# A change to a kernel

A Trainium2 kernel in raw Bass. Each change is traced through the code before it is run; then its result is given, and at the end why.

## The inputs

From the reference program:

~~~python
D_MODEL = 2048
BATCH = 1
SEQ = 256
DEPTH = 1
RMS_EPS = 1e-6
ROPE_THETA = 10000.0
MIX_WIDTH = D_MODEL
HG_WIDTH = MIX_WIDTH // 2
HG_DK = 128
HG_DV = 128
HG_HEADS = HG_WIDTH // HG_DV
HG_CHUNK = 64
NSA_WIDTH = MIX_WIDTH - HG_WIDTH
NSA_DH = 64
NSA_HEADS = NSA_WIDTH // NSA_DH
NSA_KV = 2
NSA_REP = NSA_HEADS // NSA_KV
CMP_LEN = 32
CMP_STRIDE = 16
CMP_HIDDEN = 256
SEL_LEN = 64
SEL_TOP = 16
WINDOW = 512
Q_BLOCK = 128
MEM_LEN = 256
X_HEADS = 4
X_DH = 128
D_FF = ((8 * D_MODEL // 3) + 255) // 256 * 256
IN_SIZES = (HG_HEADS * HG_DK, HG_HEADS * HG_DK, HG_WIDTH, HG_WIDTH,
            NSA_WIDTH,
            NSA_KV * NSA_DH, NSA_KV * NSA_DH,
            NSA_KV * NSA_DH, NSA_KV * NSA_DH,
            NSA_KV * NSA_DH, NSA_KV * NSA_DH,
            NSA_HEADS * 3)
D_IN = sum(IN_SIZES)
kernel_name = "hybrid_hgrn2_nsa_macaron_layer"
~~~

The reference program's inputs, by name, type and shape:

~~~text
x: float32 [1, 256, 2048]
mem: float32 [1, 256, 2048]
positions: int32 [1, 256]
ffn1_norm: float32 [1, 2048]
ffn1_w_gate: float32 [1, 2048, 5632]
ffn1_w_up: float32 [1, 2048, 5632]
ffn1_w_down: float32 [1, 5632, 2048]
mix_norm: float32 [1, 2048]
w_in: float32 [1, 2048, 5936]
hgrn_lb_logits: float32 [2, 1024]
hgrn_out_norm: float32 [1, 1024]
nsa_cmp_pe: float32 [1, 32, 64]
nsa_cmp_k_w1: float32 [1, 2048, 256]
nsa_cmp_k_w2: float32 [1, 256, 64]
nsa_cmp_v_w1: float32 [1, 2048, 256]
nsa_cmp_v_w2: float32 [1, 256, 64]
w_out: float32 [1, 2048, 2048]
xattn_norm: float32 [1, 2048]
mem_norm: float32 [1, 2048]
xattn_wq: float32 [1, 2048, 512]
xattn_wk: float32 [1, 2048, 512]
xattn_wv: float32 [1, 2048, 512]
xattn_wo: float32 [1, 512, 2048]
ffn2_norm: float32 [1, 2048]
ffn2_w_gate: float32 [1, 2048, 5632]
ffn2_w_up: float32 [1, 2048, 5632]
ffn2_w_down: float32 [1, 5632, 2048]
final_norm: float32 [2048]
~~~

## The kernel

This version passes the check below. Parts that the changes do not touch are left out, as marked.

~~~python
from contextlib import ExitStack
import concourse.bass as bass
from concourse import mybir
P = 128
F32 = mybir.dt.float32
F32R = mybir.dt.float32r
I32 = mybir.dt.int32
U8 = mybir.dt.uint8
ALU = mybir.AluOpType
ACT = mybir.ActivationFunctionType
AX_X = mybir.AxisListType.X
D = 2048
SEQ = 256
NT = SEQ // P
MEM = 256
EPS = 1e-6
D_FF = 5632
HG_HEADS, HG_D = 8, 128
HG_W = HG_HEADS * HG_D
NSA_HEADS, NSA_KV, DH = 16, 2, 64
REP = NSA_HEADS // NSA_KV
CMP_LEN, CMP_STRIDE, CMP_HIDDEN = 32, 16, 256
N_CMP = (SEQ - CMP_LEN) // CMP_STRIDE + 1
CPAD = 16
X_HEADS, X_DH = 4, 128
D_IN = 4 * HG_W + NSA_HEADS * DH + 6 * NSA_KV * DH + NSA_HEADS * 3
C_NSA = 4 * HG_W
C_KV = NSA_HEADS * DH
C_GATE = C_KV + 6 * NSA_KV * DH
W_NSA = C_GATE + NSA_HEADS * 3
W_Z = (W_NSA + 63) // 64 * 64
NEG = -1e30
TWO_PI = 6.283185307179586
PI_A = 6.28125
PI_B = 0.00193500518798828125
PI_C = TWO_PI - PI_A - PI_B
ROUND = 12582912.0
NW = 512
KT_U = 2
SLOTS = 4
KD = D // P
KF = D_FF // P
U_G = KD // KT_U
U_D = KF // KT_U
FF_CHUNKS = D_FF // NW
D_CHUNKS = D // NW
IN_GROUPS = ([(C_NSA + C_KV, NW), (C_NSA + C_KV + NW, D_IN - C_NSA - C_KV - NW),
# ... lines 48 to 51 left out
U_IN = U_DN1 + U_D * D_CHUNKS
CMP = -1
MID = ([(g, j) for g in range(5) for j in range(U_G)] + [(5, j) for j in range(6)]
       + [(CMP, j) for j in range(U_G)] + [(5, j) for j in range(6, U_G)]
       + [(g, j) for g in range(6, len(IN_GROUPS)) for j in range(U_G)])
OUT_ORDER = ([(n, j) for n in (0, 1) for j in (4, 5)] + [(n, j) for n in (0, 1) for j in (6, 7)]
             + [(n, j) for n in (2, 3) for j in (4, 5, 6, 7)])
OUT_NSA = len(OUT_ORDER)
OUT_COLS = (2, 3, 0, 1)
OUT_ORDER += [(n, j) for n in OUT_COLS for j in range(4)]
U_CMP = U_IN + MID.index((CMP, 0))
U_OUT = U_IN + len(MID)
FILL_ROPE, FILL_ROPED, FILL_Q, FILL_K, FILL_CMP = 1, 2, 2, 2, U_G
FILL_HID, FILL_KV, FILL_SC, FILL_PC = 2, 2, 2, 4
_LEFT = (len(MID) - 4 * U_G - 8 * FILL_ROPE - FILL_ROPED - FILL_Q - FILL_K - FILL_CMP - FILL_HID - FILL_KV - FILL_SC
         - FILL_PC)
SLOTS_U, SLOTS_ALL = 35, 36
ITEM_UNITS = [_LEFT * (i + 1) // SLOTS_U - _LEFT * i // SLOTS_U for i in range(SLOTS_U)]
HG_STEPS = 3 + 2 * 7
HG_FILL = (0, 1, 2, 4, 6, 8, 10, 12, 14, 16)
assert U_IN + 4 * U_G + 8 * FILL_ROPE + FILL_ROPED + FILL_Q + FILL_K == U_CMP
U_MEMK = U_OUT + U_G * D_CHUNKS
U_XQ = U_MEMK + U_G
U_MEMV = U_XQ + U_G
U_XO = U_MEMV + U_G
U_XOG = X_HEADS // KT_U
MEMT_AT = (7, 9, 15)
X_AT, X_SQ = (6, 8, 9, 10), (5, 7, 9, 11)
WARM = 16
FIRST = 2
U_GU2 = U_XO + U_XOG * D_CHUNKS
GATE2 = -2
XO_GATE = ((0, 0), (0, 1), (1, 0), (1, 1), (2, 0), (2, 1), (GATE2, 0), (GATE2, 1), (3, 0), (3, 1))
assert len(XO_GATE) == U_XOG * D_CHUNKS + 2
U_DN2 = U_GU2 + 2 * U_G * FF_CHUNKS
U_END = U_DN2 + U_D * D_CHUNKS
B_H1 = 0
B_MIXN = B_H1 + FF_CHUNKS
B_MIX = B_MIXN + 4
B_XAN = B_MIX + 2
B_KX = B_XAN + 4
B_F2N = B_KX + 1
B_H2 = B_F2N + 4
V_F1, V_MIX, V_XA, V_MEM, V_F2, V_LB, V_PE, V_HG = 0, 16, 32, 48, 64, 80, 96, 112
V_ROWS = 120
C_ACT = 768
N_F1, N_MEM, N_MIX, N_XA, N_F2, N_FIN = range(6)
LEVELS = [1, 2, 4, 8, 16, 32, 64]
CB = 32
N_IN = 5
def layer_program(nc, a, c, out):
    with ExitStack() as ctx:
        def sem(name):
            return ctx.enter_context(nc.semaphore(name))
        arena = ctx.enter_context(nc.sbuf_tensor("arena", [P, 206 * 1024], U8))
        base = (nc.sbuf_base - 206 * 1024 + 63) // 64 * 64
        at = [base]
        def put(name, shape, dt, size=4):
            n = size
            for s in shape[1:]:
                n *= s
            t = nc.alloc_sbuf_tensor_at(name, shape, dt, offset=at[0])
            at[0] += (n + 31) // 32 * 32
            return t
        x = put("x", [P, NT, D], F32)
        at_xT = [at[0]]
        xT_hi = put("xT_hi", [P, KD, SEQ], F32R)
        xT_lo = put("xT_lo", [P, KD, SEQ], F32R)
        xt_end = at[0]
        w_raw_at = at[0]
        w_raw = put("w_raw", [P, SLOTS, KT_U, NW], F32)
        w_hi = put("w_hi", [P, SLOTS, KT_U, NW], F32R)
        w_lo = put("w_lo", [P, SLOTS, KT_U, NW], F32R)
        ang_at = at[0]
        sg = put("silu_gate", [P, NT, NW], F32)
        hb = put("ff_hidden", [P, NT, NW], F32)
        keep = at[0]
        kxT = put("kxT", [P, X_HEADS, MEM], F32)
# ... lines 130 to 132 left out
        memt_raw = [nc.alloc_sbuf_tensor_at(f"memt_raw{i}", [P, 4, MEM], F32, offset=keep + 4096 * i) for i in range(2)]
        ident = put("ident", [P, P], F32)
        causal = put("causal", [P, SEQ], F32)
        cmp_add = put("cmp_add", [P, NT, N_CMP], F32)
        cmp_mul = put("cmp_mul", [P, NT, N_CMP], F32)
        diag_blk = put("diag_blk", [P, REP], F32)
        inv_f = put("inv_f", [P, DH // 2], F32)
        pos_i = put("pos_i", [P, NT], I32)
        pos_f = put("pos_f", [P, NT], F32)
        vec = put("vec", [P, V_ROWS], F32)
        sin_t = put("sin_t", [P, NT, DH // 2], F32)
        cos_t = put("cos_t", [P, NT, DH // 2], F32)
        ang = nc.alloc_sbuf_tensor_at("ang", [P, 4, NT, DH // 2], F32, offset=ang_at)
        ss = put("ss", [P, 6, NT, 4], F32)
        var = put("var", [P, 6, NT], F32)
        std = put("std", [P, 6, NT], F32)
        rstd = put("rstd", [P, 6, NT], F32)
        lb_w = put("lb_w", [P, 5, HG_HEADS], F32)
        w2 = put("w2", [P, 2, 2, DH], F32)
        at[0] = (at[0] - w_raw_at + 511) // 512 * 512 + w_raw_at
        ff = at[0]
        ffT_hi = put("ffT_hi", [P, KF, SEQ], F32R)
        ffT_lo = put("ffT_lo", [P, KF, SEQ], F32R)
        ff_end = at[0]
        assert ff_end <= base + 206 * 1024, ff_end - base
        def place(name, shape, off, dt=F32):
            n = 1 if dt == U8 else 4
            for s in shape[1:]:
                n *= s
            assert ff + off + n <= ff_end, name
            return nc.alloc_sbuf_tensor_at(name, shape, dt, offset=ff + off)
        xt_raw = place("xt_raw", [P, KD, SEQ], 0)
        warm_up = place("warm_up", [P, P], 16384)
        z_qf = place("z_qf", [P, NT, 2 * HG_W], 0)
        z_ig = place("z_ig", [P, NT, 2 * HG_W], 16384)
        z_n = place("z_n", [P, NT, W_Z], 32768)
        o1 = 32768 + 4 * NT * W_Z
# ... lines 170 to 195 left out
        def place_xt(name, shape):
            n = 4
            for d in shape[1:]:
                n *= d
            t_ = nc.alloc_sbuf_tensor_at(name, shape, F32, offset=xt[0])
            xt[0] += n
            assert xt[0] <= xt_end, name
            return t_
# ... lines 204 to 210 left out
        att = place("att", [P, HG_HEADS, NT, P], 0)
        att_x = place("att_x", [P, HG_HEADS, P], 8192)
        att_c = place("att_c", [P, HG_HEADS, NT, CB], 12288)
        lvl_f32 = place("lvl_f32", [P, N_IN * CB // 2 + CB], 86016)
        lvl_mask = place("lvl_mask", [P, N_IN, CB // 2], 88064, U8)
        ident_c = lvl_f32[:, N_IN * CB // 2:]
        qx = place("qx", [P, NT, X_HEADS * X_DH], 16384)
        qxT = place("qxT", [P, X_HEADS, SEQ], 20480)
        mix_hi = place("mix_hi", [P, KD // 2, SEQ], 0, F32R)
        mix_lo = place("mix_lo", [P, KD // 2, SEQ], 8192, F32R)
        px = place("px", [P, X_HEADS, NT, MEM], 0)
        pxT = place("pxT", [P, X_HEADS, MEM // P, SEQ], 8192)
        xst = place("xst", [P, 3, X_HEADS, NT], 45056)
        OX = 40
        MEM_T = 28
        psum = ctx.enter_context(nc.psum_tensor("psum", [P, 8, 512], F32))
        pair = [psum[:, 0:2, :], psum[:, 2:4, :]]
        turn = [psum[:, 4:6, :].rearrange("p b (k t) -> p (b k) t", t=SEQ),
                psum[:, 6:8, :].rearrange("p b (k t) -> p (b k) t", t=SEQ)]
        gate2 = psum[:, 6:8, :]
        hturn = [psum[:, 4 + 2 * b:6 + 2 * b, :].rearrange("p b (k t) -> p (b k) t", t=SEQ) for b in range(2)]
        w_loaded = [sem(f"w_loaded{i}") for i in range(SLOTS)]
        w_hi_ready = sem("w_hi_ready")
        w_lo_ready = sem("w_lo_ready")
        unit_done = sem("unit_done")
# ... lines 236 to 352 left out
        block = ctx.enter_context(nc.Block())
        def cols(w, j, c0, width):
            return w[KT_U * P * j:KT_U * P * (j + 1), c0:c0 + width].rearrange("(k p) n -> p k n", p=P)
        def dyn_cols(w, j, chunk):
            return w[KT_U * P * j:KT_U * P * (j + 1), bass.ts(chunk, NW)].rearrange("(k p) n -> p k n", p=P)
        @block.sync
        def _(sp):
            def load(u, slot, src, first=False):
                if not first:
                    sp.wait_ge(w_lo_ready, u - (SLOTS - 1))
                sp.dma_start(w_raw[:, slot, :, 0:src.shape[2]], src).then_inc(w_loaded[slot], 16)
            def load_mem(i):
                sp.dma_start(mem_x[i % 2][:], a["mem"][:, i * NW:(i + 1) * NW].rearrange("(t p) n -> p t n", p=P))\
                  .then_inc(mem_loaded[i % 2], 16)
            def load_memt(i):
                sp.dma_start(memt_raw[i % 2][:], a["memt"][4 * P * i:4 * P * (i + 1), :].rearrange("(k p) t -> p k t", p=P))\
                  .then_inc(memt_loaded[i % 2], 16)
            def load_xt(j):
                sp.dma_start(xt_raw[:, KT_U * j:KT_U * j + KT_U, :],
                             a["xt"][KT_U * P * j:KT_U * P * (j + 1), :].rearrange("(k p) t -> p k t", p=P))\
                  .then_inc(xt_loaded[j], 16)
            def gate_up(u0, wg, wu, k0):
                for k in range(k0, 2 * U_G):
                    w, j = (wg, wu)[k // U_G], k % U_G
# ... lines 377 to 396 left out
            def down(u0, w):
                for n in range(D_CHUNKS):
                    for j in range(U_D):
                        u = u0 + U_D * n + j
                        if u == U_DN1:
                            load_mem(0)
                            load_mem(1)
                        if u in (U_DN1 + 20, U_DN1 + 21):
                            sp.wait_ge(mem_sq, u - U_DN1 - 19)
                            load_mem(u - U_DN1 - 18)
                        load(u, u % SLOTS, cols(w, j, n * NW, NW))
            sp.dma_start(vec[:], a["vec"]).then_inc(vec_loaded, 16)
            gate_up(U_GU1, a["g1"], a["u1"], 0)
            down(U_DN1, a["d1"])
# ... lines 411 to 448 left out
        def _(act):
            chain = [0]
            def link(ins):
                chain[0] += 1
                ins.then_inc(act_step, 1)
                act.wait_ge(act_step, chain[0])
            def split(u, slot, turn_no, first=False):
                act.wait_ge(w_loaded[slot], 16 * turn_no)
                if not first:
                    act.wait_ge(unit_done, u - (SLOTS - 1))
                nc.scalar.activation(w_hi[:, slot], w_raw[:, slot], ACT.Copy).then_inc(w_hi_ready, 1)
            def step(u):
                if u + SLOTS < U_END:
                    split(u + SLOTS, u % SLOTS, u // SLOTS + 2)
            mid = [0]
            def fill(n):
                for _ in range(n):
                    step(U_IN + mid[0])
                    mid[0] += 1
            def take(b, pos, dst, kt, scale=None, junk=None):
                act.wait_ge(turned, b + 1)
                if scale is None:
                    nc.scalar.activation(dst[:, kt:kt + 4, :] if isinstance(kt, int) else dst[:, bass.ts(kt[0], 4), :],
                                         turn[pos], ACT.Copy).then_inc(turn_hi, 1)
                    return
                for j in range(4):
                    last = nc.scalar.activation(dst[:, kt + j, :], turn[pos][:, j, :], ACT.Copy,
                                                scale=vec[:, scale + j:scale + j + 1])
                last.then_inc(turn_hi, 1)
            def squares(src, norm, n):
                for t in range(NT):
                    last = nc.scalar.activation(sg[:, t, :], src[:, t, n * NW:(n + 1) * NW], ACT.Square,
                                                accum_out=ss[:, norm, t, n:n + 1])
                last.then_inc(sq_done, 1)
                sq[0] += 1
                act.wait_ge(sq_done, sq[0])
            sq = [0]
            def root(norm):
                act.wait_ge(var_ready, norm + 1)
                nc.scalar.activation(std[:, norm, :], var[:, norm, :], ACT.Sqrt).then_inc(std_ready, 1)
            def load_table(i):
                if i == 0:
                    act.dma_start(pos_i[:], a["pos"].rearrange("(t p) -> p t", p=P), allow_slow_non_contiguous=True)\
                       .then_inc(const_loaded, 16)
                elif i < 6:
                    dst, name = ((inv_f, "inv_f"), (causal, "causal"), (cmp_add, "cmp_add"), (cmp_mul, "cmp_mul"),
                                 (diag_blk, "diag_blk"))[i - 1]
                    act.dma_start(dst[:], c[name]).then_inc(const_loaded, 16)
                else:
                    act.dma_start(w2[:, i - 6], a[("kw2", "vw2")[i - 6]].rearrange("(k p) n -> p k n", p=P))\
                       .then_inc(const_loaded, 16)
            def split_cols(dst, kt, src, k0, scale, done, count=4):
                for j in range(count):
                    last = nc.scalar.activation(dst[:, kt + j, :], src[:, k0 + j, :], ACT.Copy,
                                                scale=vec[:, scale + j:scale + j + 1])
                last.then_inc(done, 1)
            def split_x(j):
                act.wait_ge(xt_loaded[j], 16)
                split_cols(xT_hi, KT_U * j, xt_raw, KT_U * j, V_F1 + KT_U * j, xs_hi, KT_U)
            def split_mem(n):
                act.wait_ge(memt_loaded[n % 2], 16 * (n // 2 + 1))
                split_cols(ffT_hi, MEM_T + 4 * n, memt_raw[n % 2], 0, V_MEM + 4 * n, memt_hi)
            def mem_squares(n):
                act.wait_ge(mem_loaded[n % 2], 16 * (n // 2 + 1))
                for t in range(NT):
                    last = nc.scalar.activation(sg[:, t, :], mem_x[n % 2][:, t, :], ACT.Square,
                                                accum_out=ss[:, N_MEM, t, n:n + 1])
                last.then_inc(mem_sq, 1)
                act.wait_ge(mem_sq, n + 1)
            act.wait_ge(warm, 1)
            nc.scalar.activation(std[:, N_F1, :], std[:, N_F1, :], ACT.Copy)
            act.wait_ge(vec_loaded, 16)
            for j in range(FIRST):
                for k in range(KT_U):
# ... lines 523 to 527 left out
                    nc.scalar.activation(xT_hi[:, kt, :], xt_raw[:, kt, :], ACT.Copy,
                                         scale=vec[:, V_F1 + kt:V_F1 + kt + 1]).then_inc(xs_hi if last else first_hi, 1)
                    if j == 0:
                        act.wait_ge(w_loaded[0] if k else w_first, 16)
# ... lines 532 to 581 left out
            def ffn_down(u0, norm, b_h, b_x, s_x, xr):
                for n in range(D_CHUNKS):
# ... lines 584 to 604 left out
                    if b_x is None and n == D_CHUNKS - 1:
                        nc.scalar.activation(std[:, norm, :], rstd[:, N_F2, :], ACT.Sqrt)
                        for t in range(NT):
# ... lines 608 to 613 left out
                            nc.scalar.activation(x[:, t, C_ACT:D - NW], x[:, t, C_ACT:D - NW], ACT.Copy,
                                                 scale=rstd[:, norm, t:t + 1]).then_inc(out_scaled, 1)
                        return
                    act.wait_ge(x_ready, xr + n + 1)
# ... lines 618 to 630 left out
            for b in range(2):
                act.wait_ge(q_turned, b + 1)
                nc.scalar.activation(qT[:, 4 * b:4 * b + 4, :], turn[b], ACT.Copy).then_inc(q_taken, 1)
            fill(FILL_Q)
            act.wait_ge(k_turned, 1)
            nc.scalar.activation(kT[:].rearrange("p b g s -> p (b g) s"), turn[0], ACT.Copy).then_inc(k_taken, 1)
            act.wait_ge(blk_ready, 1)
            nc.scalar.activation(blk_hi[:], blk[:], ACT.Copy).then_inc(blk_hi_ready, 1)
            fill(FILL_K)
            fill(FILL_CMP)
# ... lines 641 to 648 left out
            nc.scalar.activation(scT[:].rearrange("p s q -> p (s q)"), psum[:, 6:8, :].rearrange("p b n -> p (b n)"),
                                 ACT.Copy).then_inc(sc_copied, 1)
            for t in range(NT):
                act.wait_ge(sc_ready, t + 1)
                nc.scalar.activation(pc[:, t, :], pc[:, t, :], ACT.Exp, scale=DH ** -0.5).then_inc(ec_ready, 1)
            fill(FILL_PC)
            act.wait_ge(pc_turned, 1)
            nc.scalar.activation(pcT[0:REP * N_CMP], psum[0:REP * N_CMP, 6, :].rearrange("p (t g s) -> p t g s", t=NT, g=2),
                                 ACT.Copy).then_inc(pcT_ready, 1)
            def width(i):
                return P if i < 8 else 2 * P
            def exps(i):
                t, h0 = i // 8, 2 * (i % 8)
                act.wait_ge(s_taken, i + 1)
                for hh in range(2):
                    for b in range(2):
                        w = width(i)
                        r = prob[i % 3][:, hh, b * w:(b + 1) * w]
                        last = nc.scalar.activation(r, r, ACT.Exp, scale=DH ** -0.5,
                                                    bias=mx[:, t, h0 + hh, b:b + 1],
                                                    accum_out=sm[:, t, h0 + hh, b:b + 1])
                last.then_inc(e_ready, 1)
            def takeT(m):
                act.wait_ge(p_turned, m + 1)
                if m >= 2:
                    act.wait_ge(pv_done, m - 1)
                w = 2 * width(m // 2)
                nc.scalar.activation(probT[:, m % 2, 0:w], psum[:, 6, 0:w], ACT.Copy).then_inc(pT_ready, 1)
            def take_pair(i):
                act.wait_ge(p_turned, 2 * i + 2)
                if i:
                    act.wait_ge(pv_done, 2 * i)
                nc.scalar.activation(probT[:, :, 0:2 * P], psum[:, 6, :].rearrange("p (x s) -> p x s", x=2),
                                     ACT.Copy).then_inc(pT_ready, 2)
            hg_at = [0]
            def recurrence_step():
# ... lines 685 to 694 left out
                elif k == 1:
                    for b in range(2):
                        act.wait_ge(hq_turned, b + 1)
                        nc.scalar.activation(qfT[:, 4 * b:4 * b + 4, :], hturn[b], ACT.Copy).then_inc(hq_taken, 1)
                elif k == 2:
                    act.wait_ge(z_ready, len(IN_GROUPS))
# ... lines 701 to 722 left out
            def out_fill(n):
                for _ in range(n):
                    step(U_OUT + out_at[0])
                    out_at[0] += 1
            def slot(q):
                if q < SLOTS_U:
                    fill(ITEM_UNITS[q])
                else:
                    out_fill(1)
            def take_o(k):
                t, g = k // 2, k % 2
                act.wait_ge(pv_done, REP * (k + 1))
                nc.scalar.activation(nsa_hi[:, 4 * g:4 * g + 4, t * P:(t + 1) * P],
                                     psum[:, 7, :].rearrange("p (j s) -> p j s", s=P), ACT.Copy).then_inc(o_hi, 1)
            for i in range(18):
                if 2 <= i < 10:
# ... lines 739 to 758 left out
            nc.scalar.activation(att_x[:].rearrange("p h s -> p (h s)"),
                                 psum[:, 6:8, :].rearrange("p b n -> p (b n)"), ACT.Copy).then_inc(cross_taken, 1)
            out_fill(1)
            for t in range(NT):
# ... lines 763 to 794 left out
            for j in range(U_G):
                step(U_XQ + j)
                if j == 2:
                    act.wait_ge(turned, B_KX + 1)
                    nc.scalar.activation(kxT[:, 0:2, :], turn[0][:, 0:2, :], ACT.Copy).then_inc(turn_hi, 1)
            step(U_MEMV)
            step(U_MEMV + 1)
            act.wait_ge(qx_turned, 1)
            nc.scalar.activation(qxT[:], turn[0], ACT.Copy).then_inc(qx_taken, 1)
            step(U_MEMV + 2)
            for h in range(X_HEADS):
                act.wait_ge(xm_ready, h + 1)
                for t in range(NT):
                    last = nc.scalar.activation(px[:, h, t, :], psum[:, 4 + h, t * MEM:(t + 1) * MEM], ACT.Exp,
                                                scale=X_DH ** -0.5, bias=xst[:, 0, h, t:t + 1],
                                                accum_out=xst[:, 1, h, t:t + 1])
                last.then_inc(xe_ready, 1)
                if h % 2:
                    step(U_MEMV + 3 + h // 2)
            for h in range(X_HEADS):
                act.wait_ge(xp_turned, h + 1)
                nc.scalar.activation(pxT[:, h].rearrange("p k s -> p (k s)"), psum[:, 4 + h, :], ACT.Copy)\
                  .then_inc(xpT_ready, 1)
                if h % 2:
                    step(U_MEMV + 5 + h // 2)
            act.wait_ge(unit_done, U_MEMV + U_G)
            nc.scalar.activation(vx[:, 1, :], pair[0][:, 1, :], ACT.Copy, scale=rstd[:, N_MEM, 1:2]).then_inc(vx_ready, 1)
            step(U_MEMV + 7)
            for i in range(2):
                act.wait_ge(xo_done, i + 1)
                nc.scalar.activation(ffT_hi[:, OX + 2 * i:OX + 2 * i + 2, :], turn[0][:, 2 * i:2 * i + 2, :], ACT.Copy)\
                  .then_inc(xo_hi, 1)
            for i in range(4):
                step(U_XO + i)
            take(B_F2N, 0, xT_hi, 0, V_F2)
            step(U_XO + 4)
            step(U_XO + 5)
            take(B_F2N + 1, 0, xT_hi, 4, V_F2 + 4)
            step(U_XO + 6)
            act.wait_ge(x_ready, 8 + 1)
            squares(x, N_F2, 0)
            step(U_XO + 7)
            take(B_F2N + 2, 0, xT_hi, 8, V_F2 + 8)
# ... lines 838 to 844 left out
        def _(dve):
            chain = [0]
            def link(ins):
                chain[0] += 1
                ins.then_inc(dve_step, 1)
                dve.wait_ge(dve_step, chain[0])
            def split(u, slot):
                dve.wait_ge(w_hi_ready, u + 1)
                nc.vector.tensor_tensor(w_lo[:, slot], w_raw[:, slot], w_hi[:, slot].bitcast(F32), ALU.subtract)\
                  .then_inc(w_lo_ready, 1)
            def step(u):
                if u + SLOTS < U_END:
                    split(u + SLOTS, u % SLOTS)
            mid = [0]
            def fill(n):
                for _ in range(n):
# ... lines 861 to 864 left out
                    if g != CMP and j == U_G - 1:
                        c0, width = IN_GROUPS[g]
                        dst, d0 = ((z_n, c0 - C_NSA) if c0 >= C_NSA else
                                   (z_ig, c0 - 2 * HG_W) if c0 >= 2 * HG_W else (z_qf, c0))
                        dve.wait_ge(unit_done, u + 1)
                        for t in range(NT):
                            last = nc.vector.tensor_scalar(dst[:, t, d0:d0 + width], pair[g % 2][:, t, 0:width],
                                                           rstd[:, N_MIX, t:t + 1], None, ALU.mult)
                        last.then_inc(z_ready, 1)
            def take(b, pos, lo, klo, hi, khi, scale=None):
                dve.wait_ge(turn_hi, b + 1)
                if scale is None:
                    dyn = not isinstance(klo, int)
                    lo_v = lo[:, bass.ts(klo[0], 4), :] if dyn else lo[:, klo:klo + 4, :]
                    hi_v = hi[:, bass.ts(khi[0], 4), :] if dyn else hi[:, khi:khi + 4, :]
                    nc.vector.tensor_tensor(lo_v, turn[pos], hi_v.bitcast(F32), ALU.subtract).then_inc(turn_lo, 1)
                    return
                for j in range(4):
                    last = nc.vector.scalar_tensor_tensor(
                        out=lo[:, klo + j, :], in0=turn[pos][:, j, :], scalar=vec[:, scale + j:scale + j + 1],
                        in1=hi[:, khi + j, :].bitcast(F32), op0=ALU.mult, op1=ALU.subtract)
                last.then_inc(turn_lo, 1)
            def variance(norm, sq, done=None):
                dve.wait_ge(done or sq_done, sq)
                link(nc.vector.tensor_reduce(var[:, norm, :], ss[:, norm], AX_X, ALU.add))
                nc.vector.tensor_scalar(var[:, norm, :], var[:, norm, :], 1.0 / D, EPS, ALU.mult, ALU.add)\
                  .then_inc(var_ready, 1)
            def inverse(norm):
                dve.wait_ge(std_ready, norm + 1)
                nc.vector.reciprocal(rstd[:, norm, :], std[:, norm, :]).then_inc(rstd_ready, 1)
                dve.wait_ge(rstd_ready, norm + 1)
            def split_cols(lo, klo, src, k0, hi, khi, scale, done, count=4):
                for j in range(count):
                    last = nc.vector.scalar_tensor_tensor(
                        out=lo[:, klo + j, :], in0=src[:, k0 + j, :], scalar=vec[:, scale + j:scale + j + 1],
                        in1=hi[:, khi + j, :].bitcast(F32), op0=ALU.mult, op1=ALU.subtract)
                last.then_inc(done, 1)
            def split_x(j):
                dve.wait_ge(xs_hi, j + 1)
                k = KT_U * j
                split_cols(xT_lo, k, xt_raw, k, xT_hi, k, V_F1 + k, xs_lo, KT_U)
            def split_mem(n):
                dve.wait_ge(memt_hi, n + 1)
                split_cols(ffT_lo, MEM_T + 4 * n, memt_raw[n % 2], 0, ffT_hi, MEM_T + 4 * n, V_MEM + 4 * n, memt_lo)
            def lower_bound_args():
                l0, l1 = vec[:, V_LB:V_LB + 8], vec[:, V_LB + 8:V_LB + 16]
                link(nc.vector.tensor_tensor(lb_w[:, 4, :], l0, l1, ALU.max))
                nc.vector.tensor_tensor(lb_w[:, 0, :], l0, lb_w[:, 4, :], ALU.subtract)
                nc.vector.tensor_tensor(lb_w[:, 1, :], l1, lb_w[:, 4, :], ALU.subtract).then_inc(lb_exp, 1)
            def lower_bound():
                dve.wait_ge(lb_exp, 2)
                link(nc.vector.tensor_tensor(lb_w[:, 4, :], lb_w[:, 2, :], lb_w[:, 3, :], ALU.add))
                link(nc.vector.reciprocal(lb_w[:, 4, :], lb_w[:, 4, :]))
                link(nc.vector.tensor_tensor(lb_w[:, 0, :], lb_w[:, 2, :], lb_w[:, 4, :], ALU.mult))
                link(nc.vector.tensor_scalar(lb_w[:, 1, :], lb_w[:, 0, :], -1.0, 1.0, ALU.mult, ALU.add))
# ... lines 920 to 936 left out
            for j in range(FIRST):
                for k in range(KT_U):
# ... lines 939 to 946 left out
                    if last:
                        lo.then_inc(xs_lo, 1)
                        dve.wait_ge(w_hi_ready, j + 1)
                    else:
# ... lines 951 to 956 left out
            def ffn_up(u0, norm, b_h, b_x3, s_x3, base_c, sq):
# ... lines 958 to 980 left out
                with dve.Fori(1, FF_CHUNKS) as ch:
                    body(ch, False)
            def residual(src, n, factor):
                for t in range(NT):
                    xc = x[:, t, n * NW:(n + 1) * NW]
                    last = nc.vector.scalar_tensor_tensor(out=xc, in0=src[:, t, :], scalar=factor, in1=xc,
                                                          op0=ALU.mult, op1=ALU.add)
                last.then_inc(x_ready, 1)
# ... lines 989 to 1054 left out
            dve.wait_ge(blk_hi_ready, 1)
            nc.vector.tensor_tensor(blk_lo[:], blk[:], blk_hi[:].bitcast(F32), ALU.subtract).then_inc(blk_lo_ready, 1)
            fill(FILL_K)
            fill(FILL_CMP)
# ... lines 1059 to 1080 left out
            for t in range(NT):
# ... lines 1082 to 1092 left out
                link(nc.vector.tensor_reduce(cm, p3, AX_X, ALU.max))
                nc.vector.tensor_tensor(p3, p3, cm.unsqueeze(2).broadcast_to(sh), ALU.subtract).then_inc(sc_ready, 1)
            for t in range(NT):
                p3 = pc[:, t, :].rearrange("p (h n) -> p h n", n=N_CMP)
# ... lines 1097 to 1133 left out
            def take_o(k):
                t, g = k // 2, k % 2
                dve.wait_ge(o_hi, k + 1)
                nc.vector.tensor_tensor(nsa_lo[g][:, :, t * P:(t + 1) * P],
                                        psum[:, 7, :].rearrange("p (j s) -> p j s", s=P),
                                        nsa_hi[:, 4 * g:4 * g + 4, t * P:(t + 1) * P].bitcast(F32),
                                        ALU.subtract).then_inc(o_taken, 1)
            out_at = [0]
            def out_fill(n):
                for _ in range(n):
                    i = out_at[0]
                    out_at[0] += 1
                    if i < OUT_NSA and OUT_ORDER[i] in ((0, 7), (1, 7)):
                        c = OUT_ORDER[i][0]
                        dve.wait_ge(unit_done, U_OUT + i + 1)
                        for t in range(NT):
                            xc = x[:, t, c * NW:(c + 1) * NW]
                            last = nc.vector.tensor_tensor(xc, pair[c][:, t, :], xc, ALU.add)
                        last.then_inc(x_part, 1)
                    step(U_OUT + i)
            hg_at = [0]
            def recurrence_step():
# ... lines 1156 to 1208 left out
                nc.vector.copy_predicated(
                    a5[:, :, :, 1, :], m4.broadcast_to([P, 8, CB // (2 * m), m]),
                    psum[:, 4 + n % 4, 0:4 * CB].rearrange("p (c b m) -> p c b m", c=8, m=m)).then_inc(lv_taken, 1)
            def slot(q):
                if q < SLOTS_U:
                    fill(ITEM_UNITS[q])
                else:
                    out_fill(1)
# ... lines 1217 to 1276 left out
            for j in range(U_G):
                step(U_XQ + j)
                if j == 2:
                    dve.wait_ge(turn_hi, B_KX + 1)
                    nc.vector.tensor_copy(kxT[:, 2:4, :], turn[0][:, 2:4, :]).then_inc(turn_lo, 1)
            dve.wait_ge(unit_done, U_XQ + U_G)
            for t in range(NT):
# ... lines 1284 to 1287 left out
            for h in range(X_HEADS):
                dve.wait_ge(xs_done, h + 1)
                link(nc.vector.tensor_reduce(xst[:, 2, h, :], psum[:, 4 + h, :].rearrange("p (t s) -> p t s", t=NT),
                                             AX_X, ALU.max))
                nc.vector.tensor_scalar(xst[:, 0, h, :], xst[:, 2, h, :], -X_DH ** -0.5, None, ALU.mult)\
                  .then_inc(xm_ready, 1)
            for h in range(X_HEADS):
                dve.wait_ge(xe_ready, h + 1)
                link(nc.vector.reciprocal(xst[:, 2, h, :], xst[:, 1, h, :]))
                for t in range(NT):
                    last = nc.vector.tensor_scalar(px[:, h, t, :], px[:, h, t, :], xst[:, 2, h, t:t + 1], None, ALU.mult)
                last.then_inc(xp_ready, 1)
                if h % 2:
                    step(U_MEMV + 3 + h // 2)
            for j in range(5, U_G - 1):
                step(U_MEMV + j)
            dve.wait_ge(unit_done, U_MEMV + U_G)
            nc.vector.tensor_scalar(vx[:, 0, :], pair[0][:, 0, :], rstd[:, N_MEM, 0:1], None, ALU.mult).then_inc(vx_ready, 1)
            step(U_MEMV + U_G - 1)
            for i in range(2):
                dve.wait_ge(xo_hi, i + 1)
                nc.vector.tensor_tensor(ffT_lo[:, OX + 2 * i:OX + 2 * i + 2, :], turn[0][:, 2 * i:2 * i + 2, :],
                                        ffT_hi[:, OX + 2 * i:OX + 2 * i + 2, :].bitcast(F32),
                                        ALU.subtract).then_inc(xo_lo, 1)
            def residual_xo(n, u):
                dve.wait_ge(unit_done, u + 1)
                residual(pair[(n + 1) % 2], n, 1.0)
            step(U_XO)
            residual_xo(0, U_XO + 1)
            step(U_XO + 1)
            step(U_XO + 2)
            residual_xo(1, U_XO + 3)
            step(U_XO + 3)
            take(B_F2N, 0, xT_lo, 0, xT_hi, 0, V_F2)
            step(U_XO + 4)
# ... lines 1323 to 1352 left out
        def _(pool):
            for n in range(2 * len(LEVELS) - 2):
                m = LEVELS[n // 2]
                hs = slice(4 * (n % 2), 4 * (n % 2) + 4)
                t4 = tots[m][:, hs].rearrange("p h (b x) -> p (h b) x", x=2)
                if n < 2:
                    pool.wait_ge(kf_ready, n + 1)
                else:
                    pool.wait_ge(tot_ready, n - 1)
                nc.gpsimd.tensor_tensor(tots[2 * m][:, hs].rearrange("p h b -> p (h b)"),
                                        t4[:, :, 0], t4[:, :, 1], ALU.mult).then_inc(tot_ready, 1)
            pool.wait_ge(hq_turned, 2)
            pool.wait_ge(tot_ready, 2 * len(LEVELS) - 2)
            for i, (r0, r1, c0, c1) in enumerate(((CB, 2 * CB, 0, CB), (3 * CB, P, 2 * CB, 3 * CB), (2 * CB, P, 0, 2 * CB))):
                if i:
                    pool.wait_ge(att_zeroed, i)
                nc.gpsimd.memset(att[r0:r1, :, :, c0:c1].rearrange("p h t s -> p (h t) s"), 0.0).then_inc(att_zeroed, 1)
        @block.tensor
        def _(pe):
            def unit(u, slot, hi, khi, lo, klo, dst, width, first, last, by_tile=False):
                if by_tile:
                    pe.wait_ge(first_lo, u + 1)
                else:
                    pe.wait_ge(w_lo_ready, u + 1)
                for kk in range(KT_U):
                    if by_tile and kk:
                        pe.wait_ge(xs_lo, u + 1)
                        pe.wait_ge(w_lo_ready, u + 1)
                    for t in range(NT):
                        ts = slice(t * P, (t + 1) * P)
                        passes = ((hi[:, khi + kk, ts], w_hi), (hi[:, khi + kk, ts], w_lo), (lo[:, klo + kk, ts], w_hi))
                        for n, (act_t, w) in enumerate(passes):
                            mm = nc.tensor.matmul(dst[:, t, 0:width], act_t, w[:, slot, kk, 0:width],
                                                  start=(first and kk == 0 and n == 0),
                                                  stop=(last and kk == KT_U - 1 and n == 2))
                mm.then_inc(unit_done, 1)
            def half_unit(u, k0, dst, t, last):
                if t == 0:
                    pe.wait_ge(w_lo_ready, u + 1)
                ts = slice(t * P, (t + 1) * P)
                for kk in range(KT_U):
                    passes = ((ffT_hi[:, k0 + kk, ts], w_hi), (ffT_hi[:, k0 + kk, ts], w_lo), (ffT_lo[:, k0 + kk, ts], w_hi))
                    for n, (act_t, w) in enumerate(passes):
                        mm = nc.tensor.matmul(dst[:, t, :], act_t, w[:, u % SLOTS, kk, :], start=False,
                                              stop=(last and kk == KT_U - 1 and n == 2))
                if last:
                    mm.then_inc(fin_done, 1)
            def batch(b, pos, src, wait_taken=True):
                if wait_taken:
                    pe.wait_ge(turn_lo, b)
                for j in range(4):
                    for t in range(NT):
                        tr = nc.tensor.transpose(turn[pos][:, j, t * P:(t + 1) * P], src(j, t), ident[:])
                tr.then_inc(turned, 1)
            def x_tiles(n):
                return lambda j, t: x[:, t, (4 * n + j) * P:(4 * n + j + 1) * P]
# ... lines 1409 to 1568 left out
            def scores(i):
                t, h0 = i // 8, 2 * (i % 8)
                w = P if t == 0 else 2 * P
                if i:
                    pe.wait_ge(s_taken, i)
                for hh in range(2):
                    h = h0 + hh
                    r = slice((h % 2) * DH, (h % 2 + 1) * DH)
                    for b in range(2):
                        mm = nc.tensor.matmul(psum[:, 4 + hh, b * w:(b + 1) * w], qT[r, h // 2, t * P:(t + 1) * P],
                                              kT[r, b, h // REP, 0:w], start=True, stop=True)
                mm.then_inc(s_done, 1)
            def turn_p(m):
                i, hh = m // 2, m % 2
                w = P if i < 8 else 2 * P
                pe.wait_ge(p_ready, i + 1)
                if m == 0:
                    pe.wait_ge(pcT_ready, 1)
                else:
                    pe.wait_ge(pT_ready, m)
                for k in range(2 * w // P):
                    tr = nc.tensor.transpose(psum[:, 6, k * P:(k + 1) * P], prob[i % 3][:, hh, k * P:(k + 1) * P], ident[:])
                tr.then_inc(p_turned, 1)
            def turn_pair(i):
                pe.wait_ge(p_ready, i + 1)
                pe.wait_ge(pcT_ready, 1)
                if i:
                    pe.wait_ge(pT_ready, 2 * i)
                for c in range(4):
                    tr = nc.tensor.transpose(psum[:, 6, c * P:(c + 1) * P],
                                             prob[i % 3][:, c // 2, (c % 2) * P:(c % 2 + 1) * P], ident[:])
                tr.then_inc(p_turned, 2)
# ... lines 1601 to 1622 left out
            def turn_qf(b, col):
                for j in range(4):
                    for t in range(NT):
                        c0 = col + (4 * b + j) * HG_D
                        tr = nc.tensor.transpose(hturn[b][:, j, t * P:(t + 1) * P], z_qf[:, t, c0:c0 + HG_D], ident[:])
                return tr
# ... lines 1629 to 1680 left out
            def out_fill(n):
                for _ in range(n):
# ... lines 1683 to 1700 left out
                    unit(u, u % SLOTS, mix_hi, 2 * j, mix_lo, 2 * j, pair[c % 2], NW, c < 2 and j == 0, j == 3)
            def slot(q):
                if q < SLOTS_U:
                    fill(ITEM_UNITS[q])
                else:
                    out_fill(1)
# ... lines 1707 to 1737 left out
            for t in range(NT):
                if t:
                    pe.wait_ge(cross_taken, 1)
                for h in range(HG_HEADS):
# ... lines 1742 to 1744 left out
                    if t == 1:
                        mm = nc.tensor.matmul(dst, att_x[:, h, :], z_ig[:, 0, vs], start=False, stop=True)
                mm.then_inc(ho_done, 1)
            out_fill(3)
            pe.wait_ge(mix_ready, 1)
            for m in range(2):
                batch(B_MIX + m, m,
                      lambda j, t: z_ig[:, t, HG_W + (4 * m + j) * P:HG_W + (4 * m + j + 1) * P], False)
            out_fill(1)
            for i in range(D_CHUNKS):
                out_fill(3)
                if i:
                    pe.wait_ge(x_ready, 4 + i)
                    batch(B_XAN + i - 1, 0, x_tiles(OUT_COLS[i - 1]))
                out_fill(1)
            pe.wait_ge(x_ready, 4 + 3)
            for j in range(U_G):
                if j % 2 == 0:
                    pe.wait_ge(memt_lo, j // 2 + 1)
                u = U_MEMK + j
                unit(u, u % SLOTS, ffT_hi, MEM_T + 2 * j, ffT_lo, MEM_T + 2 * j, pair[0], NW, j == 0, j == U_G - 1)
                if j == 3:
                    pe.wait_ge(x_ready, 8)
                    batch(B_XAN + 3, 0, x_tiles(OUT_COLS[3]))
            pe.wait_ge(x_ready, 8)
            for j in range(U_G):
                if j == 0:
                    pe.wait_ge(turn_lo, B_XAN + 4)
                u = U_XQ + j
                unit(u, u % SLOTS, xT_hi, 2 * j, xT_lo, 2 * j, pair[1], NW, j == 0, j == U_G - 1)
                if j == 1:
                    pe.wait_ge(kv_taken, 1)
                    batch(B_KX, 0, lambda h, t: hb[:, t, h * P:(h + 1) * P])
            def value_unit(j):
                u = U_MEMV + j
                unit(u, u % SLOTS, ffT_hi, MEM_T + 2 * j, ffT_lo, MEM_T + 2 * j, pair[0], NW, j == 0, j == U_G - 1)
            value_unit(0)
            value_unit(1)
            pe.wait_ge(qx_ready, 1)
            pe.wait_ge(turn_lo, B_KX + 1)
            for h in range(X_HEADS):
                for t in range(NT):
                    tr = nc.tensor.transpose(turn[0][:, h, t * P:(t + 1) * P], qx[:, t, h * X_DH:(h + 1) * X_DH], ident[:])
            tr.then_inc(qx_turned, 1)
            value_unit(2)
            pe.wait_ge(qx_taken, 1)
            for h in range(X_HEADS):
                for t in range(NT):
                    mm = nc.tensor.matmul(psum[:, 4 + h, t * MEM:(t + 1) * MEM], qxT[:, h, t * P:(t + 1) * P],
                                          kxT[:, h, :], start=True, stop=True)
                mm.then_inc(xs_done, 1)
            value_unit(3)
            value_unit(4)
            for h in range(X_HEADS):
                pe.wait_ge(xp_ready, h + 1)
                for k in range(MEM // P):
# ... lines 1801 to 1866 left out
def kernel(**inputs):
# ... lines 1868 to 1887 left out
    for name, value in laid.items():
        arrays["in_" + name] = np.ascontiguousarray(value)
        given[name] = nc.dram_tensor("in_" + name, arrays["in_" + name].shape,
                                     mybir.dt.from_np(arrays["in_" + name].dtype), kind="ExternalInput").ap()
    for name, value in constants().items():
        arrays["c_" + name] = value
        tables[name] = nc.dram_tensor("c_" + name, value.shape, mybir.dt.from_np(value.dtype),
                                      kind="ExternalInput").ap()
    out = nc.dram_tensor("out", (SEQ, D), F32, kind="ExternalOutput").ap()
# ... lines 1897 to 1900 left out
~~~

## The check

Each version is built for the chip and then run in the instruction-level simulator with its race detector on. The run must end, and the outputs must be finite and agree with the reference within bounds. A version can fail by a data race, a semaphore race, a deadlock, NaN or inf, wrong values, a read of memory that it has not written, or a refusal by the build. The simulator fills memory that was never written with NaN and refuses most reads of bytes that still belong to an earlier tile. The race detector takes semaphore waits and drains, with what follows from them, as order. Queue order serves between TensorE's matmuls and transposes, except in the row-tile case below; on another engine it does not order a compute instruction's write after an earlier compute instruction's read, whatever the distance. It also counts as data races, when nothing orders them, two engines on one PSUM bank and 32-partition quadrant, reads included; two matmuls from different row tiles of one tiling mode into one bank and quadrant; and two Pool instructions in which different Q7 cores both read or both write the same 16 partitions, the cores being counted from each operand's start partition. A wait on an engine's compute instruction covers its earlier compute instructions. Most reads of SBUF or PSUM bytes last written under another tensor's name are refused, padding included.

## Change 1, to the kernel above

~~~diff
--- before.py
+++ after.py
@@ -103,8 +103,8 @@
     with ExitStack() as ctx:
         def sem(name):
             return ctx.enter_context(nc.semaphore(name))
-        arena = ctx.enter_context(nc.sbuf_tensor("arena", [P, 206 * 1024], U8))
-        base = (nc.sbuf_base - 206 * 1024 + 63) // 64 * 64
+        arena = ctx.enter_context(nc.sbuf_tensor("arena", [P, 212800], U8))
+        base = (nc.sbuf_base - 212800 + 63) // 64 * 64
         at = [base]
         def put(name, shape, dt, size=4):
             n = size
@@ -151,10 +151,11 @@
         w2 = put("w2", [P, 2, 2, DH], F32)
         at[0] = (at[0] - w_raw_at + 511) // 512 * 512 + w_raw_at
         ff = at[0]
-        ffT_hi = put("ffT_hi", [P, KF, SEQ], F32R)
-        ffT_lo = put("ffT_lo", [P, KF, SEQ], F32R)
+        ffT_hi = put("ffT_hi", [P, KF, SEQ + 8], F32R)
+        at[0] += 256
+        ffT_lo = put("ffT_lo", [P, KF, SEQ + 8], F32R)
         ff_end = at[0]
-        assert ff_end <= base + 206 * 1024, ff_end - base
+        assert ff_end <= base + 212800, ff_end - base
         def place(name, shape, off, dt=F32):
             n = 1 if dt == U8 else 4
             for s in shape[1:]:
@@ -468,7 +469,7 @@
             def take(b, pos, dst, kt, scale=None, junk=None):
                 act.wait_ge(turned, b + 1)
                 if scale is None:
-                    nc.scalar.activation(dst[:, kt:kt + 4, :] if isinstance(kt, int) else dst[:, bass.ts(kt[0], 4), :],
+                    nc.scalar.activation(dst[:, kt:kt + 4, 0:SEQ] if isinstance(kt, int) else dst[:, bass.ts(kt[0], 4), 0:SEQ],
                                          turn[pos], ACT.Copy).then_inc(turn_hi, 1)
                     return
                 for j in range(4):
@@ -499,7 +500,7 @@
                        .then_inc(const_loaded, 16)
             def split_cols(dst, kt, src, k0, scale, done, count=4):
                 for j in range(count):
-                    last = nc.scalar.activation(dst[:, kt + j, :], src[:, k0 + j, :], ACT.Copy,
+                    last = nc.scalar.activation(dst[:, kt + j, 0:SEQ], src[:, k0 + j, :], ACT.Copy,
                                                 scale=vec[:, scale + j:scale + j + 1])
                 last.then_inc(done, 1)
             def split_x(j):
@@ -822,7 +823,7 @@
             step(U_MEMV + 7)
             for i in range(2):
                 act.wait_ge(xo_done, i + 1)
-                nc.scalar.activation(ffT_hi[:, OX + 2 * i:OX + 2 * i + 2, :], turn[0][:, 2 * i:2 * i + 2, :], ACT.Copy)\
+                nc.scalar.activation(ffT_hi[:, OX + 2 * i:OX + 2 * i + 2, 0:SEQ], turn[0][:, 2 * i:2 * i + 2, :], ACT.Copy)\
                   .then_inc(xo_hi, 1)
             for i in range(4):
                 step(U_XO + i)
@@ -875,8 +876,8 @@
                 dve.wait_ge(turn_hi, b + 1)
                 if scale is None:
                     dyn = not isinstance(klo, int)
-                    lo_v = lo[:, bass.ts(klo[0], 4), :] if dyn else lo[:, klo:klo + 4, :]
-                    hi_v = hi[:, bass.ts(khi[0], 4), :] if dyn else hi[:, khi:khi + 4, :]
+                    lo_v = lo[:, bass.ts(klo[0], 4), 0:SEQ] if dyn else lo[:, klo:klo + 4, 0:SEQ]
+                    hi_v = hi[:, bass.ts(khi[0], 4), 0:SEQ] if dyn else hi[:, khi:khi + 4, 0:SEQ]
                     nc.vector.tensor_tensor(lo_v, turn[pos], hi_v.bitcast(F32), ALU.subtract).then_inc(turn_lo, 1)
                     return
                 for j in range(4):
@@ -896,8 +897,8 @@
             def split_cols(lo, klo, src, k0, hi, khi, scale, done, count=4):
                 for j in range(count):
                     last = nc.vector.scalar_tensor_tensor(
-                        out=lo[:, klo + j, :], in0=src[:, k0 + j, :], scalar=vec[:, scale + j:scale + j + 1],
-                        in1=hi[:, khi + j, :].bitcast(F32), op0=ALU.mult, op1=ALU.subtract)
+                        out=lo[:, klo + j, 0:SEQ], in0=src[:, k0 + j, :], scalar=vec[:, scale + j:scale + j + 1],
+                        in1=hi[:, khi + j, 0:SEQ].bitcast(F32), op0=ALU.mult, op1=ALU.subtract)
                 last.then_inc(done, 1)
             def split_x(j):
                 dve.wait_ge(xs_hi, j + 1)
@@ -1306,8 +1307,8 @@
             step(U_MEMV + U_G - 1)
             for i in range(2):
                 dve.wait_ge(xo_hi, i + 1)
-                nc.vector.tensor_tensor(ffT_lo[:, OX + 2 * i:OX + 2 * i + 2, :], turn[0][:, 2 * i:2 * i + 2, :],
-                                        ffT_hi[:, OX + 2 * i:OX + 2 * i + 2, :].bitcast(F32),
+                nc.vector.tensor_tensor(ffT_lo[:, OX + 2 * i:OX + 2 * i + 2, 0:SEQ], turn[0][:, 2 * i:2 * i + 2, :],
+                                        ffT_hi[:, OX + 2 * i:OX + 2 * i + 2, 0:SEQ].bitcast(F32),
                                         ALU.subtract).then_inc(xo_lo, 1)
             def residual_xo(n, u):
                 dve.wait_ge(unit_done, u + 1)
@@ -1369,7 +1370,7 @@
                 nc.gpsimd.memset(att[r0:r1, :, :, c0:c1].rearrange("p h t s -> p (h t) s"), 0.0).then_inc(att_zeroed, 1)
         @block.tensor
         def _(pe):
-            def unit(u, slot, hi, khi, lo, klo, dst, width, first, last, by_tile=False):
+            def unit(u, slot, hi, khi, lo, klo, dst, width, first, last, by_tile=False, back=False):
                 if by_tile:
                     pe.wait_ge(first_lo, u + 1)
                 else:
@@ -1380,10 +1381,13 @@
                         pe.wait_ge(w_lo_ready, u + 1)
                     for t in range(NT):
                         ts = slice(t * P, (t + 1) * P)
-                        passes = ((hi[:, khi + kk, ts], w_hi), (hi[:, khi + kk, ts], w_lo), (lo[:, klo + kk, ts], w_hi))
+                        hi_t, lo_t = hi[:, khi + kk, ts], lo[:, klo + kk, ts]
+                        passes = ((hi_t, w_hi), (hi_t, w_lo), (lo_t, w_hi))
                         for n, (act_t, w) in enumerate(passes):
-                            mm = nc.tensor.matmul(dst[:, t, 0:width], act_t, w[:, slot, kk, 0:width],
-                                                  start=(first and kk == 0 and n == 0),
+                            to, of = dst[:, t, 0:width], w[:, slot, kk, 0:width]
+                            if back:
+                                to, of = to[:, ::-1], of[:, ::-1]
+                            mm = nc.tensor.matmul(to, act_t, of, start=(first and kk == 0 and n == 0),
                                                   stop=(last and kk == KT_U - 1 and n == 2))
                 mm.then_inc(unit_done, 1)
             def half_unit(u, k0, dst, t, last):
@@ -1762,7 +1766,8 @@
                 if j % 2 == 0:
                     pe.wait_ge(memt_lo, j // 2 + 1)
                 u = U_MEMK + j
-                unit(u, u % SLOTS, ffT_hi, MEM_T + 2 * j, ffT_lo, MEM_T + 2 * j, pair[0], NW, j == 0, j == U_G - 1)
+                unit(u, u % SLOTS, ffT_hi, MEM_T + 2 * j, ffT_lo, MEM_T + 2 * j, pair[0], NW, j == 0, j == U_G - 1,
+                     back=True)
                 if j == 3:
                     pe.wait_ge(x_ready, 8)
                     batch(B_XAN + 3, 0, x_tiles(OUT_COLS[3]))
@@ -1777,7 +1782,8 @@
                     batch(B_KX, 0, lambda h, t: hb[:, t, h * P:(h + 1) * P])
             def value_unit(j):
                 u = U_MEMV + j
-                unit(u, u % SLOTS, ffT_hi, MEM_T + 2 * j, ffT_lo, MEM_T + 2 * j, pair[0], NW, j == 0, j == U_G - 1)
+                unit(u, u % SLOTS, ffT_hi, MEM_T + 2 * j, ffT_lo, MEM_T + 2 * j, pair[0], NW, j == 0, j == U_G - 1,
+                     back=True)
             value_unit(0)
             value_unit(1)
             pe.wait_ge(qx_ready, 1)
~~~

### Trace

1. The hunks in order.
- Arena: 206*1024 = 210944 bytes becomes 212800, and `base` follows.
- `ffT_hi` and `ffT_lo` go from `[P, 44, 256]` to `[P, 44, 264]`, with 256 bytes between them. The assert follows.
- ACT `take`, `split_cols` and the `xo_hi` copy: `0:SEQ` on the destination.
- DVE `take`, `split_cols` and the `xo_lo` subtract: `0:SEQ` on the ffT and xT operands.
- PE `unit`: new `back`, which reverses the PSUM output and the moving weights along the free dim.
- The U_MEMK and U_MEMV units pass `back=True` (`pair[0]`, banks 0 and 1).
- No semaphore is touched.

2. Does the space still close? Per partition: `x`, `xT_hi`, `xT_lo` take 49152; `w_raw`, `w_hi`, `w_lo` take 49152, giving 98304; `sg`, `hb` take 8192, giving 106496; `kxT` takes 4096. Lines 130 to 132 are left out. `memt_raw` covers 8192 bytes from `keep`, which fits one more 4096-byte tensor there, giving 114688. The small tables: 512 + 1024 + 128 + 128 + 32 + 128 + 32 + 32 + 480 + 256 + 256 + 192 + 64 + 64 + 64 + 160 + 1024 = 4576, giving 119264. Rounding from `w_raw_at` = 49152: 70112 goes to 70144, so `ff` is 119296. The old end is 119296 + 90112 = 209408, under 210944. The new tensors are 44*264*4 = 46464 each, and 46464 is a multiple of 32. The new end is 119296 + 46464 + 256 + 46464 = 212480, under 212800 by 320. The Trainium skill's SBUF page gives about 208 KiB usable, so the arena of 212800 fits only narrowly. On this sum, with one tensor inferred, the assert holds.

3. Are the slices right? `take` has `dst[:, kt:kt + 4, 0:SEQ]` against `turn[pos]` of shape [P, 4, 256], so the shapes match, and for `xT_hi` with 256 columns the slice is the whole row. `take` with a scale writes `dst[:, kt + j, :]` unsliced, but its printed calls go to `xT_hi`, still 256 wide. `split_cols` writes 256 columns per tile. PE reads `ts` = 0:128 and 128:256, never columns 256 to 263. The padding is not read by any printed line. The uses inside `ffn_up` and `ffn_down` are left out.

4. Does reversal change the product? With `back`, `to[:, ::-1]` at position i is column 511-i, and `of[:, ::-1]` at i is weight column 511-i. Each output column still receives its own weight column. `start` and `stop` are unchanged, the output is one 2 KiB bank, and all columns of it are covered in each matmul. The first matmul (j = 0, kk = 0, n = 0, for each t) clears that bank's bits; later passes accumulate in the same columns. Width is 512 in both calls. The operand dtypes stay as before. The Trainium skill does not say that a matmul operand may not step by -1, so no refusal can be derived here.

5. Now the overlays, since `place` takes fixed offsets from `ff` while tile strides went from 1024 to 1056. `ffT_hi` tile k now covers k*1056 to k*1056 + 1056. Tiles that live beside overlays are the memory tiles, MEM_T = 28 to 43: formerly 28672 to 45056, now 29568 to 46464. In `ffT_lo`, base 46720, they run from 76288 to 93184, formerly 73728 to 90112.

6. Against `mix_hi`, `mix_lo` (0 to 16384), `qx` (16384 to 20480), `qxT` (20480 to 24576), `px` and `pxT` (0 to 16384): all lie below 29568. `z_ig` ends at 32768 and its last quarter, from 28672, already met the memory tiles; the start only moved up. `lvl_f32` and `lvl_mask` at 86016 and 88064 were inside the old lo range too. The new hi bytes are 45056 to 46464.

7. What is placed there? `xst = place("xst", [P, 3, X_HEADS, NT], 45056)` is 3*4*2*4 = 96 bytes, 45056 to 45152. Before, 45056 was the first byte of `ffT_lo` tile 0, outside the memory tiles. Now `ffT_hi` is 46464 long, so those bytes are inside it: 42*1056 = 44352, and 45056 - 44352 = 704, so `xst` covers bytes 704 to 800 of tile 42, columns 176 to 199. These are real data columns, not padding.

8. Is tile 42 live while `xst` is written? `split_mem(3)` writes tiles 28 + 12 = 40 to 43 through `split_cols(ffT_hi, MEM_T + 4 * n, ...)`. U_MEMK unit j = 7 reads 42 and 43, which is before the cross attention. `value_unit(j)` reads the same tiles again with `MEM_T + 2 * j`: j = 0 reads 28, 29; j = 4 reads 36, 37; j = 7 reads 42, 43. For t = 1, `ts` is 128:256, which includes 176 to 199.

9. In what order do the `xst` writes and the j = 7 read stand? DVE waits `xs_done` >= h + 1, then writes `xst[:, 2, h, :]` and `xst[:, 0, h, :]` for h = 0 to 3. Its next loop waits `xe_ready`, takes the reciprocals, and at h = 1 runs `step(U_MEMV + 3 + h // 2)`, that is `step(U_MEMV + 3)`, which splits unit U_MEMV + 7 and increments `w_lo_ready`. PE's `unit` for U_MEMV + 7 waits `pe.wait_ge(w_lo_ready, u + 1)`. So all four max rows and the scaled rows in `xst` are written before that unit can read. The PE lines that call `value_unit(7)` are left out, but ACT and DVE both wait `unit_done` >= `U_MEMV + U_G`, so it does run, and the semaphore wait holds wherever it is called.

10. Could anything rewrite tile 42 under the ffT name between? The only printed later writer is the `xo_hi` copy to tiles 40 to 43 (OX = 40), after `xo_done`. ACT issues it after waiting `unit_done` for all the value units. So at unit 7 columns 176 to 199 still hold softmax maxima, sums and reciprocals last written under `xst`. The check refuses such a read; otherwise V for memory positions 176 to 199 would be wrong.

11. Might a race come first? The reciprocals for h = 2 and 3 follow the `w_lo_ready` increment for unit 7, so their order against PE depends on whether it first waits `xp_ready` 3 and 4; the place of the `value_unit(7)` call is in lines left out. That is possible, not shown. `xst` against the U_MEMK read is ordered: the later `xs_done` increment comes from PE after that unit, and DVE waits for it. `xst`'s own readers use bytes written under `xst` after the memory split.

12. Weighing: the reversed matmuls give the same sums and carry only a residual risk of a build refusal. The arena sum closes narrowly. The certain fault is the fixed offset 45056 of `xst`, now inside live tile 42 of `ffT_hi`. Forecast: the simulator should refuse PE's read of that tile in value unit 7, because its bytes were last written under another tensor's name.

Verdict before the run: it reads memory that it has not written, or goes out of bounds (chance of passing: 4 in 100).

### Result

The version read memory that it had not written, or went out of bounds.

~~~text
RuntimeError: Attempt to read data for sbuf tensor ffT_hi_82 (id: 40) accessed memory that's potentially conflicting with
  - xst_135 (line 164, 
~~~

## Trying a fix

Steps 7 to 10 found this fault. `ffT_hi_82` is the tensor being read; `xst_135` and line 164, where the message is cut, belong to the bytes' other owner. A repair must keep `xst` outside both ffT tensors. The 256-byte gap at 46464 holds its 96 bytes.

~~~diff
--- before.py
+++ after.py
@@ -213,6 +213,6 @@
         att_x = place("att_x", [P, HG_HEADS, P], 8192)
         att_c = place("att_c", [P, HG_HEADS, NT, CB], 12288)
-        lvl_f32 = place("lvl_f32", [P, N_IN * CB // 2 + CB], 86016)
-        lvl_mask = place("lvl_mask", [P, N_IN, CB // 2], 88064, U8)
+        lvl_f32 = place("lvl_f32", [P, N_IN * CB // 2 + CB], 90112)
+        lvl_mask = place("lvl_mask", [P, N_IN, CB // 2], 91136, U8)
         ident_c = lvl_f32[:, N_IN * CB // 2:]
         qx = place("qx", [P, NT, X_HEADS * X_DH], 16384)
@@ -222,5 +222,5 @@
         px = place("px", [P, X_HEADS, NT, MEM], 0)
         pxT = place("pxT", [P, X_HEADS, MEM // P, SEQ], 8192)
-        xst = place("xst", [P, 3, X_HEADS, NT], 45056)
+        xst = place("xst", [P, 3, X_HEADS, NT], 46464)
         OX = 40
         MEM_T = 28
~~~

`xst` ends at 46560, before `ffT_lo` at 46720; the old `z_n` there should be dead. The level tables had slid from lo tiles 40 and 42 into 37 and 39, written by `split_mem(2)`. Offsets 90112 and 91136 put them in tiles 41 and 42, in the last memory batch again, above every old overlay. No total or count changes. Left-out overlays and the reversed matmuls are the remaining risk, which is modest. Chance of passing: 85 in 100.

The patched version passed the check.

The run confirms the patch as a whole, in the check and not on a chip. It cures the fault and gives up nothing of the change. The try's "must keep `xst` outside both ffT tensors" asks too much: the kernel before the change passed with it in `ffT_lo` tile 0, so keeping off live tiles is enough. Moving `lvl_f32` and `lvl_mask` was a precaution. That the old `z_n` is dead there cannot be read from the printed lines; the pass bears it out for the check.

## Why change 1 failed

The deciding rule is the check's: most reads of SBUF or PSUM bytes last written under another tensor's name are refused. Before the change `ffT_hi` ended exactly at 45056, so `xst` lay in `ffT_lo` tile 0, clear of memory tiles 28 to 43.

By the code, the result on a chip would be wrong too: V would be computed from overwritten memory features (not run).

The trace in hindsight. Steps 7 to 10 decided it and hold: the offset arithmetic, tile 42's second use, and the `w_lo_ready` order that puts the `xst` writes of maxima first. Recounting gives the same 119296 for `ff`, 212480 for the end and columns 176 to 199.

Step 2 inferred one tensor from left-out lines; steps 3 and 11 left `ffn_up`, `ffn_down` and a PE stretch open. The patched version keeps the reversed matmuls, the padded tiles and the arena size, and passes, which settles the doubts of steps 2, 3 and 4 for the check. Step 11 missed that ACT's sums for heads 2 and 3 stand as the later reciprocals do: ACT writes them after its own `step(U_MEMV + 3)`, so their order before unit 7 rests on PE's `xp_ready` waits and on where the left-out call of `value_unit(7)` stands. The possible race of these writes with unit 7 is not shown by the failing run; the patched version cannot have it, since `xst` no longer shares bytes with `ffT_hi`.

Step 6 compared `lvl_f32` and `lvl_mask` with the old lo range only, not with the tiles inside it. By the arithmetic they had come to lie in tiles 37 and 39, filled by an earlier memory batch than before.

To carry over. When a tensor's row stride, length or offset changes, recompute every fixed-offset overlay placed from the same base against the tiles still live, including a tile that is read a second time later.
